# Ordering inside the vector-engine spectrum product of the Hyena long-convolution stage

A Trainium2 kernel in raw Bass, reviewed for correctness before it was run.

## The reference

~~~python
import math
import jax
import jax.numpy as jnp
from jax import lax
import numpy as np
D_MODEL = 1024
BATCH = 1
SEQ = 512
DEPTH = 2
GRID_W = 64
CTX_LEN = 256
EPS = 1e-6
RET_HEADS = 8
RET_DV = D_MODEL // RET_HEADS
RET_DK = RET_DV // 2
RET_CHUNK = 128
ROPE_BASE = 10000.0
CONF_WIDTH = D_MODEL // 2
CONF_TAPS = 31
HY_WIDTH = D_MODEL // 2
HY_ORDER = 2
HY_SHORT_TAPS = 3
HY_BANDS = 16
HY_EMB = 2 * HY_BANDS + 1
HY_HIDDEN = 64
HY_DECAY_SHORT_PCT = 0.3
HY_DECAY_LONG_PCT = 1.5
HY_DECAY_TARGET = 1e-2
PEER_HEADS = 8
PEER_NKEYS = 128
PEER_EXPERTS = PEER_NKEYS * PEER_NKEYS
PEER_DKEY = D_MODEL // PEER_HEADS
PEER_TOPK = 16
PEER_TOKEN_BLOCK = 128
N_BRANCH = 3
OFF_Q = 0
OFF_K = OFF_Q + RET_HEADS * RET_DK
OFF_V = OFF_K + RET_HEADS * RET_DK
OFF_G = OFF_V + RET_HEADS * RET_DV
OFF_CONF = OFF_G + RET_HEADS * RET_DV
OFF_HY = OFF_CONF + 2 * CONF_WIDTH
OFF_GATE = OFF_HY + (HY_ORDER + 1) * HY_WIDTH
IN_COLS = OFF_GATE + N_BRANCH * D_MODEL
kernel_name = "hybrid_retention_conformer_hyena_peer_dit"
def rms_norm(x, gain):
    xf = x.astype(jnp.float32)
    y = xf * lax.rsqrt(jnp.mean(xf * xf, axis=-1, keepdims=True) + EPS)
    return (y * gain.astype(jnp.float32)).astype(x.dtype)
def modulate(h, shift, scale):
    return h * (1 + scale) + shift
def adaln(cvec, w, b):
    m = (jax.nn.silu(cvec) @ w + b)[:, None, :]
    return jnp.split(m, 6, axis=-1)
def depthwise_conv(x, w, b):
    taps = w.shape[0]
    left = (taps - 1) // 2
    y = lax.conv_general_dilated(
        x, w[:, None, :].astype(x.dtype), window_strides=(1,),
        padding=[(left, taps - 1 - left)],
        dimension_numbers=('NWC', 'WIO', 'NWC'),
        feature_group_count=x.shape[-1])
    return y + b.astype(x.dtype)
def split_heads(a, d):
    return a.astype(jnp.float32).reshape(a.shape[0], a.shape[1], -1, d)
def grid_rope_angles(rows):
    rr, cc = jnp.meshgrid(jnp.arange(rows, dtype=jnp.float32),
                          jnp.arange(GRID_W, dtype=jnp.float32), indexing='ij')
    row = rr.reshape(-1)
    col = cc.reshape(-1)
    n_freq = RET_DK // 4
    inv = ROPE_BASE ** (-jnp.arange(n_freq, dtype=jnp.float32) / n_freq)
    ang = jnp.concatenate([row[:, None] * inv, col[:, None] * inv], axis=-1)
    return jnp.cos(ang), jnp.sin(ang)
def apply_rope(x, cos, sin):
    xp = x.reshape(x.shape[:-1] + (-1, 2))
    x0, x1 = xp[..., 0], xp[..., 1]
    c = cos[None, :, None, :]
    s = sin[None, :, None, :]
    return jnp.stack([x0 * c - x1 * s, x0 * s + x1 * c], axis=-1).reshape(x.shape)
def retention_chunkwise(q, k, v, log_g, s0):
    B, L, H, dk = q.shape
    dv = v.shape[-1]
    C = RET_CHUNK
    n = L // C
    qc = q.reshape(B, n, C, H, dk)
    kc = k.reshape(B, n, C, H, dk)
    vc = v.reshape(B, n, C, H, dv)
    idx = jnp.arange(C, dtype=jnp.float32)
    diff = idx[:, None] - idx[None, :]
    dmask = jnp.where(diff[None] >= 0,
                      jnp.exp(jnp.maximum(diff, 0.0)[None] * log_g[:, None, None]), 0.0)
    scores = jnp.einsum('bnihd,bnjhd->bnhij', qc, kc) * dmask
    intra = jnp.einsum('bnhij,bnjhe->bnihe', scores, vc)
    k_dec = kc * jnp.exp((C - 1 - idx)[:, None] * log_g[None, :])[:, :, None]
    chunk_kv = jnp.einsum('bnjhd,bnjhe->nbhde', k_dec, vc)
    g_chunk = jnp.exp(C * log_g)[None, :, None, None]
    def step(s, kv):
        return g_chunk * s + kv, s
    _, s_before = lax.scan(step, s0, chunk_kv)
    q_dec = qc * jnp.exp((idx + 1)[:, None] * log_g[None, :])[:, :, None]
    cross = jnp.einsum('bnihd,nbhde->bnihe', q_dec, s_before)
    return (intra + cross).reshape(B, L, H, dv)
def retention_final_states(k, v, log_g):
    L = k.shape[1]
    t = jnp.arange(L, dtype=jnp.float32)
    wf = jnp.exp((L - 1 - t)[:, None] * log_g[0][None, :])
    wb = jnp.exp(t[:, None] * log_g[1][None, :])
    s_f = jnp.einsum('blhd,lh,blhe->bhde', k, wf, v)
    s_b = jnp.einsum('blhd,lh,blhe->bhde', k, wb, v)
    return s_f, s_b
def bidir_retention(q, k, v, log_g, s0_f, s0_b):
    o_f = retention_chunkwise(q, k, v, log_g[0], s0_f)
    fl = lambda a: jnp.flip(a, axis=1)
    o_b = fl(retention_chunkwise(fl(q), fl(k), fl(v), log_g[1], s0_b))
    return o_f + o_b
def retention_branch(q, k, v, g, s0_f, s0_b, lp):
    o = bidir_retention(q, k, v, lp['log_g'], s0_f, s0_b)
    mu = jnp.mean(o, axis=-1, keepdims=True)
    var = jnp.mean(jnp.square(o - mu), axis=-1, keepdims=True)
    o = (o - mu) * lax.rsqrt(var + EPS)
    o = o.reshape(o.shape[0], o.shape[1], -1) * lp['ret_gn_g'].astype(jnp.float32)
    return (o.astype(g.dtype) * jax.nn.silu(g)) @ lp['w_br_ret']
def conformer_branch(pc, lp):
    a, b = jnp.split(pc, 2, axis=-1)
    h = depthwise_conv(a * jax.nn.sigmoid(b), lp['conf_dw_w'], lp['conf_dw_b'])
    hf = h.astype(jnp.float32)
    mu = jnp.mean(hf, axis=-1, keepdims=True)
    var = jnp.mean(jnp.square(hf - mu), axis=-1, keepdims=True)
    hn = (hf - mu) * lax.rsqrt(var + EPS) * lp['conf_ln_g'].astype(jnp.float32) + lp['conf_ln_b'].astype(jnp.float32)
    return jax.nn.silu(hn).astype(pc.dtype) @ lp['w_br_conf']
def hyena_filters(L, lp):
    f32 = jnp.float32
    t = jnp.arange(L, dtype=f32)
    t_norm = t / max(L - 1, 1)
    w_ang = 2.0 * math.pi * t / L
    bands = jnp.linspace(1e-4, HY_BANDS - 1, HY_BANDS, dtype=f32)
    feat = jnp.concatenate([t_norm[:, None], jnp.cos(w_ang[:, None] * bands),
                            -jnp.sin(w_ang[:, None] * bands)], axis=-1)
    freq = lp['hy_freq'].astype(f32)
    h = jnp.sin(freq * (feat @ lp['hy_w1'].astype(f32) + lp['hy_b1'].astype(f32)))
    h = jnp.sin(freq * (h @ lp['hy_w2'].astype(f32) + lp['hy_b2'].astype(f32)))
    h = (h @ lp['hy_w3'].astype(f32) + lp['hy_b3'].astype(f32)).reshape(L, HY_ORDER, 2, HY_WIDTH)
    deltas = jnp.abs(jnp.linspace(math.log(HY_DECAY_TARGET) / HY_DECAY_LONG_PCT,
                                  math.log(HY_DECAY_TARGET) / HY_DECAY_SHORT_PCT, HY_WIDTH, dtype=f32))
    window = jnp.exp(-t_norm[:, None] * deltas[None, :])
    h = h * window[:, None, None, :]
    h_fwd = h[:, :, 0]
    h_bwd = h[:, :, 1]
    taps = jnp.concatenate([h_fwd, jnp.zeros_like(h_fwd[:1]), jnp.flip(h_bwd[1:], axis=0)], axis=0)
    taps = taps * lax.rsqrt(jnp.sum(taps * taps, axis=0, keepdims=True) + EPS)
    return jnp.fft.rfft(taps, axis=0)
def hyena_branch(ph, filt_fft, lp):
    L = ph.shape[1]
    ph = depthwise_conv(ph, lp['hy_short_w'], lp['hy_short_b'])
    v, x1, x2 = jnp.split(ph, 3, axis=-1)
    z = v.astype(jnp.float32)
    bias = lp['hy_bias'].astype(jnp.float32)
    for o, gate in enumerate((x1, x2)):
        zf = jnp.fft.rfft(z, n=2 * L, axis=1)
        y = jnp.fft.irfft(zf * filt_fft[None, :, o, :], n=2 * L, axis=1)[:, :L]
        z = gate.astype(jnp.float32) * (y + z * bias[o])
    return z.astype(ph.dtype) @ lp['w_br_hy']
def mixer_block(p, s0_f, s0_b, rope, filt_fft, lp):
    q = split_heads(p[..., OFF_Q:OFF_K], RET_DK)
    k = split_heads(p[..., OFF_K:OFF_V], RET_DK) * RET_DK ** -0.5
    v = split_heads(p[..., OFF_V:OFF_G], RET_DV)
    if rope is not None:
        q = apply_rope(q, rope[0], rope[1])
        k = apply_rope(k, rope[0], rope[1])
    b_ret = retention_branch(q, k, v, p[..., OFF_G:OFF_CONF], s0_f, s0_b, lp)
    b_conf = conformer_branch(p[..., OFF_CONF:OFF_HY], lp)
    b_hy = hyena_branch(p[..., OFF_HY:OFF_GATE], filt_fft, lp)
    g_ret, g_conf, g_hy = jnp.split(jax.nn.sigmoid(p[..., OFF_GATE:]), N_BRANCH, axis=-1)
    return (g_ret * b_ret + g_conf * b_conf + g_hy * b_hy) @ lp['w_out']
def peer_ffn(h, w_q, sub_keys, u_tab, v_tab):
    B, L, D = h.shape
    T = B * L
    ht = h.reshape(T, D)
    q = (ht @ w_q).astype(jnp.float32).reshape(T, PEER_HEADS, 2, PEER_DKEY // 2)
    s = jnp.einsum('thpd,hpkd->thpk', q, sub_keys.astype(jnp.float32))
    s_top, i_top = lax.top_k(s, PEER_TOPK)
    cand_s = s_top[:, :, 0, :, None] + s_top[:, :, 1, None, :]
    cand_i = i_top[:, :, 0, :, None] * PEER_NKEYS + i_top[:, :, 1, None, :]
    best_s, best_j = lax.top_k(cand_s.reshape(T, PEER_HEADS, -1), PEER_TOPK)
    experts = jnp.take_along_axis(cand_i.reshape(T, PEER_HEADS, -1), best_j, axis=-1)
    gates = jax.nn.softmax(best_s, axis=-1)
    n_blk = T // PEER_TOKEN_BLOCK
    def expert_block(args):
        hb, eb, gb = args
        a = jnp.einsum('tkd,td->tk', u_tab[eb], hb)
        w = (jax.nn.gelu(a.astype(jnp.float32)) * gb).astype(hb.dtype)
        return jnp.einsum('tk,tkd->td', w, v_tab[eb])
    out = lax.map(expert_block, (ht.reshape(n_blk, PEER_TOKEN_BLOCK, D),
                                 experts.reshape(n_blk, PEER_TOKEN_BLOCK, -1),
                                 gates.reshape(n_blk, PEER_TOKEN_BLOCK, -1)))
    return out.reshape(B, L, D)
def setup_inputs(seed: int = 0) -> dict:
    key = jax.random.key(seed)
    ks = iter(jax.random.split(key, 40))
    def nrm(shape, scale):
        return jax.random.normal(next(ks), shape, jnp.float32) * scale
    D = D_MODEL
    hh = np.arange(RET_HEADS, dtype=np.float64)
    gamma0 = 1.0 - 2.0 ** (-5.0 - hh)
    base_logit = jnp.asarray(np.log(gamma0) - np.log1p(-gamma0), dtype=jnp.float32)
    return {
        'x': nrm((BATCH, SEQ, D), 1.0),
        'c': nrm((BATCH, D), 1.0),
        'ctx': nrm((BATCH, CTX_LEN, D), 1.0),
        'c_ctx': nrm((D,), 1.0),
        'ada_w': nrm((DEPTH, D, 6 * D), 0.5 * D ** -0.5),
        'ada_b': nrm((DEPTH, 6 * D), 0.02),
        'norm1_g': 1.0 + nrm((DEPTH, D), 0.02),
        'norm2_g': 1.0 + nrm((DEPTH, D), 0.02),
        'w_in': nrm((DEPTH, D, IN_COLS), D ** -0.5),
        'ret_decay_logit': base_logit + nrm((DEPTH, 2, RET_HEADS), 0.05),
        'ret_gn_g': 1.0 + nrm((DEPTH, RET_HEADS * RET_DV), 0.02),
        'w_br_ret': nrm((DEPTH, RET_HEADS * RET_DV, D), (RET_HEADS * RET_DV) ** -0.5),
        'conf_dw_w': nrm((DEPTH, CONF_TAPS, CONF_WIDTH), CONF_TAPS ** -0.5),
        'conf_dw_b': nrm((DEPTH, CONF_WIDTH), 0.02),
        'conf_ln_g': 1.0 + nrm((DEPTH, CONF_WIDTH), 0.02),
        'conf_ln_b': nrm((DEPTH, CONF_WIDTH), 0.02),
        'w_br_conf': nrm((DEPTH, CONF_WIDTH, D), CONF_WIDTH ** -0.5),
        'hy_short_w': nrm((DEPTH, HY_SHORT_TAPS, (HY_ORDER + 1) * HY_WIDTH), HY_SHORT_TAPS ** -0.5),
        'hy_short_b': nrm((DEPTH, (HY_ORDER + 1) * HY_WIDTH), 0.02),
        'hy_w1': nrm((DEPTH, HY_EMB, HY_HIDDEN), HY_EMB ** -0.5),
        'hy_b1': nrm((DEPTH, HY_HIDDEN), 0.02),
        'hy_freq': 1.0 + nrm((DEPTH, HY_HIDDEN), 0.1),
        'hy_w2': nrm((DEPTH, HY_HIDDEN, HY_HIDDEN), HY_HIDDEN ** -0.5),
        'hy_b2': nrm((DEPTH, HY_HIDDEN), 0.02),
        'hy_w3': nrm((DEPTH, HY_HIDDEN, 2 * HY_ORDER * HY_WIDTH), HY_HIDDEN ** -0.5),
        'hy_b3': nrm((DEPTH, 2 * HY_ORDER * HY_WIDTH), 0.02),
        'hy_bias': nrm((DEPTH, HY_ORDER, HY_WIDTH), 0.5),
        'w_br_hy': nrm((DEPTH, HY_WIDTH, D), HY_WIDTH ** -0.5),
        'w_out': nrm((DEPTH, D, D), D ** -0.5),
        'peer_wq': nrm((DEPTH, D, PEER_HEADS * PEER_DKEY), D ** -0.5),
        'peer_keys': nrm((DEPTH, PEER_HEADS, 2, PEER_NKEYS, PEER_DKEY // 2), (PEER_DKEY // 2) ** -0.5),
        'peer_u': nrm((DEPTH, PEER_EXPERTS, D), D ** -0.5),
        'peer_v': nrm((DEPTH, PEER_EXPERTS, D), 1.0),
        'final_g': 1.0 + nrm((D,), 0.02),
    }
def reference(x, c, ctx, c_ctx, ada_w, ada_b, norm1_g, norm2_g, w_in, ret_decay_logit, ret_gn_g,
              w_br_ret, conf_dw_w, conf_dw_b, conf_ln_g, conf_ln_b, w_br_conf, hy_short_w, hy_short_b,
              hy_w1, hy_b1, hy_freq, hy_w2, hy_b2, hy_w3, hy_b3, hy_bias, w_br_hy, w_out, peer_wq,
              peer_keys, peer_u, peer_v, final_g):
    L = x.shape[1]
    Lc = ctx.shape[1]
    ROWS = L // GRID_W
    rope = grid_rope_angles(ROWS)
    for l in range(DEPTH):
        last = l == DEPTH - 1
        lp = {
            'log_g': jax.nn.log_sigmoid(ret_decay_logit[l].astype(jnp.float32)),
            'ret_gn_g': ret_gn_g[l], 'w_br_ret': w_br_ret[l],
            'conf_dw_w': conf_dw_w[l], 'conf_dw_b': conf_dw_b[l],
            'conf_ln_g': conf_ln_g[l], 'conf_ln_b': conf_ln_b[l], 'w_br_conf': w_br_conf[l],
            'hy_short_w': hy_short_w[l], 'hy_short_b': hy_short_b[l],
            'hy_w1': hy_w1[l], 'hy_b1': hy_b1[l], 'hy_freq': hy_freq[l],
            'hy_w2': hy_w2[l], 'hy_b2': hy_b2[l], 'hy_w3': hy_w3[l], 'hy_b3': hy_b3[l],
            'hy_bias': hy_bias[l], 'w_br_hy': w_br_hy[l], 'w_out': w_out[l],
        }
        mod = adaln(c, ada_w[l], ada_b[l])
        mod_c = adaln(c_ctx[None, :], ada_w[l], ada_b[l])
        u_c = modulate(rms_norm(ctx, norm1_g[l]), mod_c[0], mod_c[1])
        if last:
            pk_c = u_c @ w_in[l][:, OFF_K:OFF_V]
            pv_c = u_c @ w_in[l][:, OFF_V:OFF_G]
        else:
            p_c = u_c @ w_in[l]
            pk_c = p_c[..., OFF_K:OFF_V]
            pv_c = p_c[..., OFF_V:OFF_G]
        s_f, s_b = retention_final_states(split_heads(pk_c, RET_DK) * RET_DK ** -0.5,
                                          split_heads(pv_c, RET_DV), lp['log_g'])
        u = modulate(rms_norm(x, norm1_g[l]), mod[0], mod[1])
        p = u @ w_in[l]
        x = x + mod[2] * mixer_block(p, s_f, s_b, rope, hyena_filters(L, lp), lp)
        x = x + mod[5] * peer_ffn(modulate(rms_norm(x, norm2_g[l]), mod[3], mod[4]),
                                  peer_wq[l], peer_keys[l], peer_u[l], peer_v[l])
        if not last:
            zero = jnp.zeros_like(s_f)
            ctx = ctx + mod_c[2] * mixer_block(p_c, zero, zero, None, hyena_filters(Lc, lp), lp)
            ctx = ctx + mod_c[5] * peer_ffn(modulate(rms_norm(ctx, norm2_g[l]), mod_c[3], mod_c[4]),
                                            peer_wq[l], peer_keys[l], peer_u[l], peer_v[l])
    return rms_norm(x, final_g)
_drawn_inputs = setup_inputs
def setup_inputs(seed=0):
    import zlib
    import numpy as np
    out = dict(_drawn_inputs(seed))
    spreads = {}
    factors = {'ret_gn_g': 3.674,
     'conf_dw_b': 2.823,
     'conf_ln_g': 3.759,
     'conf_ln_b': 3.597,
     'final_g': 2.863}
    for name, (base, spread) in spreads.items():
        noise = np.random.default_rng([zlib.crc32(name.encode()), seed]).standard_normal(out[name].shape)
        drawn = base * np.exp(spread * noise) if base else spread * noise
        out[name] = jnp.asarray(drawn.astype(out[name].dtype))
    for name, factor in factors.items():
        out[name] = (out[name] * factor).astype(out[name].dtype)
    return out
~~~

## The kernel before

This version failed with a data race:

~~~text
RaceCondition: Single-core race (core 0)
WRITE(arena) without proper synchronization with prior op READ(arena) which is DVE instruction #508, but this WRITE is only synchronized with DVE instructions through #507.
Prior Instruction I-3320 : DVE TensorTensor out=[dt.float32@arena_set+37008:[[38440, 128], [512, 2], [1, 256]]] in=[dt.float32@arena_set+16640:[[38440, 128], [512, 2], [1, 256]], dt.float32@arena_set+21112:[[38440, 128], [1024, 2], [1, 256]]] op=AluOpType.mult 
Current Instruction I-3322 : DVE TensorTensor out=[dt.float32@arena_set+16384:[[38440, 128], [1, 1024]]] in=[dt.float32@arena_set+16384:[[38440, 128], [1, 1024]], dt.float32@arena_set+20600:[[38440, 128], [1024, 2], [0, 2], [1, 256]]] op=AluOpType.mult 
~~~

Parts that the change does not touch are left out, as marked.

~~~python
import math
from contextlib import ExitStack
import numpy as np
import concourse.bass as bass
from concourse import mybir
F32 = mybir.dt.float32
U32 = mybir.dt.uint32
F32R = mybir.dt.float32r
ALU = mybir.AluOpType
ACT = mybir.ActivationFunctionType
AX = mybir.AxisListType
ds = bass.ds
P = 128
D = 1024
KC = D // P
SEQ, CTX = 512, 256
DEPTH = 2
EPS = 1e-6
GRID_W = 64
HEADS, DK, DV = 8, 64, 128
TAPS, HALF = 31, 15
CW = HW = 512
CT4 = CW // P
EMB, HID = 33, 64
NK = 128
TOPK = 16
NMIX, NQ = 92, 8
LOW = -3.0e38
# ... lines 29 to 34 left out
NPAR = _at
class Count:
    def __init__(self, nc, stack, name):
        self.sem = stack.enter_context(nc.semaphore(name))
# ... lines 39 to 43 left out
def build(nc, xT, cT, ctxT, final_g, ada, mix, peer_u, peer_uv, peer_rows, peer_v, par, hw1, hw2, hw3, keys, k_mats, k_rope,
          k_dec, k_decc, k_feat_x, k_feat_c, k_win_x, k_win_c, k_dft_x, k_dft_c, out):
    stack = ExitStack()
    with stack:
        M0 = -(-(14208 + NPAR + 265) // 8) * 8
        kept = stack.enter_context(nc.sbuf_tensor("kept", [P, M0], F32))
        sb_at = nc.sbuf_base - 4 * M0
        arena = stack.enter_context(nc.sbuf_tensor("arena", [P, 53200 - M0], F32))
        ps = stack.enter_context(nc.psum_tensor("psum", [P, 8, 512], F32))
        spec_d = nc.dram_tensor("spec_scratch", (2, 2, P, 4 * 2 * 512), F32, kind="Internal").ap()
        gate_d = nc.dram_tensor("gate_scratch", (NK, P, SEQ), F32, kind="Internal").ap()
        ctx_rows_d = nc.dram_tensor("ctx_rows_scratch", (2, P, D), F32, kind="Internal").ap()
        ctx_ids_d = nc.dram_tensor("ctx_ids_scratch", (2, P, P), U32, kind="Internal").ap()
        ctx_gates_d = nc.dram_tensor("ctx_gates_scratch", (2, P, P), F32, kind="Internal").ap()
# ... lines 58 to 99 left out
        T_OF = {"X": SEQ, "C": CTX}
# ... lines 101 to 117 left out
        SEG = {"X": 0, "C": 1}
# ... lines 119 to 377 left out
        def stage_filters(l, s):
            L = T_OF[s]
# ... lines 380 to 400 left out
            MAGIC, TWO_PI = 12582912.0, 2.0 * math.pi
            HI = float(np.float32(6.28125))
            LO = TWO_PI - HI
# ... lines 404 to 535 left out
        def stage_norm(s, norm, dst, rs):
            T = T_OF[s]
# ... lines 538 to 569 left out
        def places(s):
            T = T_OF[s]
# ... lines 572 to 745 left out
        def stage_retention(s, m):
# ... lines 747 to 749 left out
            NJ = len(tiles)
            BANKS = (0, 1, 6)
# ... lines 752 to 771 left out
            SC = DK ** -0.5
# ... lines 773 to 920 left out
        def stage_conformer(s, m):
            T = m["T"]
# ... lines 923 to 967 left out
                        act.wait_ge(blocks_done.sem, blocks_done.at(4 * i + (k + 1)))
                        act.wait_ge(bank_free.sem, bank_free.at(4 * i + (k + 1)))
                        act.activation(tmp[:, k, :], ps[:, k, 0:T], ACT.Sigmoid).then_inc(gate_ready.sem, 1)
                    for c in range(12):
                        last = act.activation(hs[:, c, :], m["hp"][:, c, 0:T], ACT.Identity, scale=short_w[:, c:c + 1],
                                              bias=short_b[:, c:c + 1])
                    last.then_inc(short_begun.sem, 1)
                    with act.Fori(0, 3) as i:
                        for k in (0, 2):
                            gate(i, k)
                    gate(3, 0)
                    act.wait_ge(dve_a.sem, dve_a.at(2))
                    act.activation(sq, hc, ACT.Square).then_inc(act_a.sem, 1)
                    act.wait_ge(pe_a.sem, pe_a.at(2))
                    act.activation(rs, ps[:, 5, 0:T], ACT.Sqrt, bias=eps).then_inc(root_ready.sem, 1)
                    gate(3, 2)
                    act.wait_ge(dve_a.sem, dve_a.at(3))
                    act.activation(sg, hc, ACT.Sigmoid).then_inc(act_a.sem, 1)
                @block.vector
                def _(dve):
                    def merge(i, k):
                        dve.wait_ge(blocks_done.sem, blocks_done.at(4 * i + (k + 1)))
                        dve.wait_ge(gate_ready.sem, gate_ready.at(2 * i + (k + 1) // 2))
                        dve.tensor_tensor(mg[:, ds(2 * T * i + (k // 2) * T, T)], ps[:, k, 0:T], tmp[:, k - 1, :], ALU.mult)\
                           .then_inc(bank_free.sem, 2)
                    def taps(first, n):
                        for tap in range(n):
                            dve.drain()
                            for c in range(CT4):
                                dve.scalar_tensor_tensor(hc[:, c, :], cp_flat[:, ds(first + (tap + c * step), T)],
                                                         w[:, ds(first + (tap + c * TAPS), 1)], hc[:, c, :], ALU.mult, ALU.add)
                    def short_tap(tap):
                        for c in range(12):
                            dve.scalar_tensor_tensor(hs[:, c, :], m["hp"][:, c, tap:tap + T], short_w[:, tap * 12 + c:tap * 12 + c + 1],
                                                     hs[:, c, :], ALU.mult, ALU.add)
                    for c in range(CT4):
                        dve.tensor_scalar(hc[:, c, :], m["cp"][:, c, 0:T], w[:, c * TAPS:c * TAPS + 1], b[:, c:c + 1], ALU.mult, ALU.add)
                    taps(1, 3)
                    with dve.Fori(0, 3) as i:
                        taps(9 * i + 4, 5)
                        merge(i, 1)
                        taps(9 * i + 9, 4)
                        merge(i, 3)
                    dve.drain().then_inc(dve_a.sem, 1)
                    merge(3, 1)
                    dve.wait_ge(pe_a.sem, pe_a.at(1))
                    dve.tensor_tensor(hc, hc, ps[:, 4, 0:T].unsqueeze(1).broadcast_to([P, 4, T]), ALU.subtract).then_inc(dve_a.sem, 1)
                    dve.wait_ge(short_begun.sem, short_begun.at(1))
                    short_tap(1)
                    dve.wait_ge(root_ready.sem, root_ready.at(1))
                    dve.reciprocal(rs, rs)
                    dve.drain()
                    dve.tensor_tensor(hc, hc, rs.unsqueeze(1).broadcast_to([P, 4, T]), ALU.mult)
                    dve.drain()
                    for c in range(CT4):
                        last = dve.tensor_scalar(hc[:, c, :], hc[:, c, :], lng[:, c:c + 1], lnb[:, c:c + 1], ALU.mult, ALU.add)
                    last.then_inc(dve_a.sem, 1)
                    merge(3, 3)
                    short_tap(2)
                    dve.wait_ge(act_a.sem, act_a.at(2))
                    dve.tensor_tensor(hc, hc, sg, ALU.mult)
            consts_in.add(16)
            pe_a.add(2)
            root_ready.add(1)
            act_a.add(2)
            dve_a.add(3)
            gate_ready.add(8)
            short_begun.add(1)
            streamed(16, 16)
        HYENA_ADDS = 54
        def stage_hyena(s, m, beside=False):
            T, nt = m["T"], m["nt"]
            ne, K2 = nt // 2, T // 2
            a = m["rest"]
            hs = area(a, 12, T)
            sums = [area(a + 6144 + 1024 * ne * odd, ne, 2, 512) for odd in range(2)]
            cross = area(a + 10240, 2, 2, 256)
            pair = area(M0 + 16384, 2, 2, 256)
            spec = [[m["hp_flat"][:, 2048 * k:2048 * k + 2048] for k in range(ne)],
                    [area(M0 + 10240, 2048), m["hp_flat"][:, 0:2048]]]
            odd_s = area(M0 + 14336, 2, 2, 256)
            ztm = m["hp_flat"][:, 4096:4096 + nt * 512].rearrange("p (a b) -> p a b", b=512)
            fwd, k_dft = m["fwd"], m["k_dft"]
            inv = area(M0 + 12288, ne, 4, K2)
            bias = par_of("hbias")
            z = hs[:, 0:4, :]
            bufs = [area(6144, D), area(7168, D), area(M0 + 17408, D), area(M0 + 15360, D)]
            adds_of = shares(HYENA_ADDS, 18)
            def half(u):
                return slice(256 * (u % 2), 256 * (u % 2) + 256)
            with nc.Block() as block:
                if beside:
                    @block.gpsimd
                    def _(pool):
                        pool.wait_ge(ctx_in.sem, ctx_in.at(32))
                        gather_ctx(pool, peer_v, bufs, 0, HYENA_ADDS)
                @block.scalar
                def _(act):
                    def keep(u):
                        act.wait_ge(pe_a.sem, pe_a.at(u + 1))
                        for b in range(ne):
                            last = act.activation(ztm[:, 2 * b:2 * b + 2, half(u)], ps[:, b, :].rearrange("p (n c) -> p n c", c=256), ACT.Copy)
                        last.then_inc(act_a.sem, 1)
                    def keep_odd(u):
                        for k in range(ne):
                            f = ne * u + k
                            act.wait_ge(pe_b.sem, pe_b.at(f + 1))
                            if f >= 2:
                                act.wait_ge(dve_b.sem, dve_b.at(f - 1))
                            act.activation(odd_s[:, f % 2], ps[:, 5 + 2 * (f % 2), :].rearrange("p (r c) -> p r c", r=2), ACT.Copy)                               .then_inc(odd_out.sem, 1)
                    if beside:
                        act.activation(ctx_weight, ctx_weight, ACT.Gelu_apprx_tanh).then_inc(ctx_gelu.sem, 1)
                    keep(0)
                    keep(1)
                    keep_odd(0)
                    keep_odd(1)
                    keep(2)
                    keep_odd(2)
                    keep(3)
                    keep_odd(3)
                @block.sync
                def _(sp):
                    if beside:
                        sp.dma_start(ctx_id, ctx_ids_d[1]).then_inc(ctx_in.sem, 16)
                        sp.dma_start(ctx_gate, ctx_gates_d[1]).then_inc(ctx_in.sem, 16)
                    sp.dma_start(m["hp_flat"][:, 0:nt * 1024], spec_d[SEG[s], 0, :, 0:nt * 1024]).then_inc(gates_in[0].sem, 16)
                    sp.dma_start(inv.rearrange("p a b c -> p (a b c)"), k_dft[1]).then_inc(consts_in.sem, 16)
                    sp.dma_start(spec[1][0], spec_d[SEG[s], 1, :, 0:2048]).then_inc(gates_in[1].sem, 16)
                    if ne > 1:
                        sp.wait_ge(spectrum_read.sem, spectrum_read.at(1))
                        sp.dma_start(spec[1][1], spec_d[SEG[s], 1, :, 2048:4096]).then_inc(gates_in[1].sem, 16)
                @block.tensor
                def _(pe):
                    def turn(u):
                        if u >= 1:
                            pe.wait_ge(act_a.sem, act_a.at(u))
                        if u >= 2:
                            pe.wait_ge(hyena_out.sem, hyena_out.at(2 * u - 2))
                        for n in range(nt):
                            for c in range(2):
                                x = z[:, 2 * (u % 2) + c, :].rearrange("p (m q) -> p q m", q=2)[:, n // ne, (n % ne) * P:(n % ne + 1) * P]
                                at = (n % 2) * 256 + c * P
                                last = pe.transpose(ps[:, n // 2, at:at + P], x, ident)
                        last.then_inc(pe_a.sem, 1)
                    def forward(u):
                        pe.wait_ge(act_a.sem, act_a.at(u + 1))
                        for k in range(ne):
                            f = ne * u + k
                            if f >= 2:
                                pe.wait_ge(dve_b.sem, dve_b.at(f - 1))
                            for odd in range(2):
                                for r in range(2):
                                    for e in range(ne):
                                        n = ne * odd + e
                                        last = pe.matmul(ps[:, 4 + 2 * (f % 2) + odd, 256 * r:256 * r + 256],
                                                         fwd[:, n, r, k * P:(k + 1) * P], ztm[:, n, half(u)],
                                                         start=e == 0, stop=e == ne - 1)
                            last.then_inc(pe_b.sem, 1)
                    def inverse(u):
                        pe.wait_ge(dve_c.sem, dve_c.at(u + 1))
                        if u >= 1:
                            pe.wait_ge(hyena_out.sem, hyena_out.at(2 * u))
                        for c in range(2):
                            at = 256 * (u % 2) + c * P
                            for odd in range(2):
                                for k in range(ne):
                                    for r in range(2):
                                        last = pe.matmul(ps[:, 2 + c, odd * K2:(odd + 1) * K2], sums[odd][:, k, r, at:at + P],
                                                         inv[:, k, 2 * odd + r, :], start=k == r == 0, stop=(k, r) == (ne - 1, 1))
                            last.then_inc(pe_c.sem, 1)
                    pe.wait_ge(consts_in.sem, consts_in.at(0))
                    turn(0)
                    forward(0)
                    turn(1)
                    forward(1)
                    pe.wait_ge(consts_in.sem, consts_in.at(16))
                    inverse(0)
                    turn(2)
                    forward(2)
                    inverse(1)
                    turn(3)
                    forward(3)
                    inverse(2)
                    inverse(3)
                @block.vector
                def _(dve):
                    def adds(n):
                        if beside:
                            ctx_adds(dve, bufs, 0, *adds_of[n])
                    def combine(u, k):
                        f = ne * u + k
                        if u == 0 and k == 0:
                            dve.wait_ge(gates_in[0].sem, gates_in[0].at(16))
                        if u == 2:
                            dve.wait_ge(gates_in[1].sem, gates_in[1].at(16 * k + 16))
                        h = spec[u // 2][k].rearrange("p (q r c) -> p q r c", q=2, r=2)
                        h_re, h_im = h[:, :, 0, half(u)], h[:, :, 1, half(u)]
                        dve.wait_ge(pe_b.sem, pe_b.at(f + 1))
                        dve.wait_ge(odd_out.sem, odd_out.at(f + 1))
                        even, odd = ps[:, 4 + 2 * (f % 2), :].rearrange("p (r c) -> p r c", r=2), odd_s[:, f % 2]
                        dve.tensor_tensor(pair[:, 0], even, odd, ALU.add)
                        dve.tensor_tensor(pair[:, 1], even, odd, ALU.subtract).then_inc(dve_b.sem, 1)
                        dve.drain()
                        dve.tensor_tensor(cross[:, :, 0, :], pair[:, :, 1, :], h_im, ALU.mult)
                        dve.tensor_tensor(cross[:, :, 1, :], pair[:, :, 0, :], h_im, ALU.mult)
                        dve.tensor_tensor(pair, pair, h_re.unsqueeze(2).broadcast_to([P, 2, 2, 256]), ALU.mult)
                        dve.drain()
                        dve.tensor_tensor(pair[:, :, 0, :], pair[:, :, 0, :], cross[:, :, 0, :], ALU.subtract)
                        dve.tensor_tensor(pair[:, :, 1, :], pair[:, :, 1, :], cross[:, :, 1, :], ALU.add)
                        dve.drain()
                        dve.tensor_tensor(sums[0][:, k, :, half(u)], pair[:, 0], pair[:, 1], ALU.add)
                        last = dve.tensor_tensor(sums[1][:, k, :, half(u)], pair[:, 0], pair[:, 1], ALU.subtract)
                        if k == ne - 1:
                            last.then_inc(dve_c.sem, 1)
                        elif u == 1:
                            last.then_inc(spectrum_read.sem, 1)
                    def finish(u, first):
                        o = u // 2
                        for c in range(2):
                            at = 2 * (u % 2) + c
                            dve.wait_ge(pe_c.sem, pe_c.at(2 * u + c + 1))
                            zc = z[:, at, :]
                            pairs = zc.rearrange("p (m q) -> p m q", q=2)
                            dve.scalar_tensor_tensor(pairs, pairs, bias[:, 4 * o + at:4 * o + at + 1],
                                                     ps[:, 2 + c, 0:T].rearrange("p (q m) -> p m q", q=2), ALU.mult, ALU.add)
                            dve.drain()
                            dve.tensor_tensor(zc, zc, hs[:, 4 * o + 4 + at, :], ALU.mult).then_inc(hyena_out.sem, 1)
                            adds(first + c)
                    if beside:
                        dve.memset(ctx_out, 0.0)
                        dve.wait_ge(ctx_in.sem, ctx_in.at(32))
                        dve.wait_ge(ctx_gelu.sem, ctx_gelu.at(1))
                        dve.tensor_tensor(ctx_weight, ctx_weight, ctx_gate, ALU.mult)
                        dve.drain()
                    adds(0)
                    combine(0, 0)
                    adds(1)
                    if ne > 1:
                        combine(0, 1)
                        adds(2)
                    combine(1, 0)
                    adds(3)
                    finish(0, 4)
                    if ne > 1:
                        combine(1, 1)
                        adds(6)
                    combine(2, 0)
                    adds(7)
                    finish(1, 8)
                    if ne > 1:
                        combine(2, 1)
                        adds(10)
                    combine(3, 0)
                    adds(11)
                    finish(2, 12)
                    if ne > 1:
                        combine(3, 1)
                        adds(14)
                    adds(15)
                    finish(3, 16)
            consts_in.add(16)
            if beside:
                ctx_in.add(32)
                ctx_gelu.add(1)
                counted_ctx(bufs, HYENA_ADDS)
            gates_in[0].add(16)
            gates_in[1].add(16 * ne)
            pe_a.add(4)
            pe_b.add(4 * ne)
            pe_c.add(8)
            act_a.add(4)
            odd_out.add(4 * ne)
            spectrum_read.add(ne - 1)
            dve_b.add(4 * ne)
            dve_c.add(4)
            hyena_out.add(8)
        def stage_merge_others(s, m, beside=False):
            T = m["T"]
            z = area(m["rest"], 12, T)[:, 0:4, :]
            tmp = area(m["rest"] + 6144, 4, T)
            part = area(m["rest"] + 8192, 4, T)
            mg = m["merged"].rearrange("p a t -> p (a t)")
            u_hi, u_lo, hi2 = m["merge_split"]
            hc_hi, hc_lo, z_hi, z_lo = m["branch_split"]
            bufs = [area(6144, D), area(7168, D), area(M0 + 24696, D), area(M0 + 25720, D)]
            with nc.Block() as block:
                if beside:
                    @block.gpsimd
                    def _(pool):
                        gather_ctx(pool, peer_v, bufs, HYENA_ADDS, P)
                @block.sync
                def _(sp):
                    load_ahead(sp, 24)
                @block.tensor
                def _(pe):
                    def merge_block(i, n):
                        k, c, kind = n % 4, n // 3, n % 3
                        pe.wait_ge(block_lo.sem, block_lo.at(12 * i + (n + 1)))
                        w = (hi2[:, k % 2, :], ring_lo[:, k, :])
                        def product(bank, x, first):
                            for j in range(len(x[0])):
                                at = slice((first + j) * P, (first + j + 1) * P)
                                last = pe_products(pe, ps[:, bank, 0:T], [v[:, at] for v in w], [v[j] for v in x],
                                                   j == 0, j == len(x[0]) - 1)
                            return last
                        def chunks(hi, lo):
                            return [[v[:, j, :] for j in range(v.shape[1])] for v in (hi, lo)]
                        if kind < 2:
                            pe.wait_ge(bank_free.sem, bank_free.at(12 * i + (3 * c + 1)))
                            last = product(2 * (c % 2) + kind, chunks(u_hi, u_lo), 0)
                        else:
                            if c == 0 and n == 2:
                                pe.wait_ge(dve_a.sem, dve_a.at(3))
                            product(4 + 2 * (c % 2), chunks(hc_hi, hc_lo), 0)
                            last = product(5 + 2 * (c % 2), chunks(z_hi, z_lo), 4)
                        last.then_inc(blocks_done.sem, 1)
                    pe.wait_ge(dve_a.sem, dve_a.at(1))
                    with pe.Fori(0, 2) as i:
                        for n in range(12):
                            merge_block(i, n)
                @block.scalar
                def _(act):
                    def gate(i, n):
                        if n % 3 < 2:
                            c, kind = n // 3, n % 3
                            act.wait_ge(blocks_done.sem, blocks_done.at(12 * i + (n + 1)))
                            act.activation(tmp[:, 2 * (c % 2) + kind, :], ps[:, 2 * (c % 2) + kind, 0:T], ACT.Sigmoid)\
                               .then_inc(gate_ready.sem, 1)
                    act_round(act, m["u"], u_hi)
                    act_round_block(act, hi2, 0, 0, 0)
                    act_round(act, m["hc"], hc_hi)
                    act_round(act, z, z_hi)
                    for i in range(2):
                        for n in range(12):
                            if 12 * i + n < 23:
                                act_round_block(act, hi2, 12 * i, 0, n + 1)
                            gate(i, n)
                @block.vector
                def _(dve):
                    def merge(i, c):
                        dve.wait_ge(gate_ready.sem, gate_ready.at(8 * i + (2 * c + 2)))
                        dve.wait_ge(blocks_done.sem, blocks_done.at(12 * i + (3 * c + 3)))
                        for r in range(2):
                            dve.tensor_tensor(part[:, 2 * (c % 2) + r, :], ps[:, 4 + 2 * (c % 2) + r, 0:T], tmp[:, 2 * (c % 2) + r, :], ALU.mult)
                        dve.drain()
                        dve.tensor_tensor(part[:, 2 * (c % 2), :], part[:, 2 * (c % 2), :], part[:, 2 * (c % 2) + 1, :], ALU.add)
                        dve.drain()
                        x = mg[:, ds(4 * T * i + c * T, T)]
                        dve.tensor_tensor(x, x, part[:, 2 * (c % 2), :], ALU.add).then_inc(bank_free.sem, 3)
                    dve_rest(dve, m["u"], u_hi, u_lo, 0)
                    dve_rest_block(dve, hi2, 0, 0)
                    dve_rest(dve, m["hc"], hc_hi, hc_lo, 8)
                    dve_rest(dve, z, z_hi, z_lo, 12)
                    for i in range(2):
                        for n in range(12):
                            if 12 * i + n < 23:
                                dve_rest_block(dve, hi2, 12 * i, n + 1)
                            if n % 3 == 2:
                                merge(i, n // 3)
                            if beside:
                                at = HYENA_ADDS + 3 * (12 * i + n)
                                ctx_adds(dve, bufs, HYENA_ADDS, at, at + 3)
                    if beside:
                        ctx_adds(dve, bufs, HYENA_ADDS, HYENA_ADDS + 72, P)
            if beside:
                counted_ctx(bufs, P - HYENA_ADDS)
            gate_ready.add(16)
            act_a.add(16)
            dve_a.add(3)
            block_hi.add(24)
            block_lo.add(24)
            streamed(24, 24)
        def stage_linear(s, x, split, evacuate):
            T = T_OF[s]
            x_hi, x_lo, hi2 = split
            with nc.Block() as block:
                @block.sync
                def _(sp):
                    load_ahead(sp, 8)
                @block.tensor
                def _(pe):
                    pe.wait_ge(dve_a.sem, dve_a.at(1))
                    pe_split_linear(pe, hi2, 0, 0, 8, (x_hi, x_lo), T)
                @block.scalar
                def _(act):
                    act_round(act, x, x_hi)
                    skewed(act, 8, lambda j, k: act_round_block(act, hi2, j, 0, k), lambda i, k: None, False, False)
                @block.vector
                def _(dve):
                    def keep(i, k):
                        dve.wait_ge(blocks_done.sem, blocks_done.at(4 * i + (k + 1)))
                        evacuate(dve, i, k).then_inc(bank_free.sem, 1)
                    dve_rest(dve, x, x_hi, x_lo, 0)
                    skewed(dve, 8, lambda j, k: dve_rest_block(dve, hi2, j, k), keep, False, False)
            act_a.add(KC)
            dve_a.add(1)
            block_hi.add(8)
            block_lo.add(8)
            streamed(8, 8)
        mod_flat = mod.rearrange("p a b -> p (a b)")
        def stage_out(s, m):
            T = T_OF[s]
            def add(dve, i, k):
                x = res_flat[s][:, ds(4 * T * i + k * T, T)]
                gate = mod_flat[:, ds(8 * i + (2 * (16 + k) + SEG[s]), 1)]
                return dve.scalar_tensor_tensor(x, ps[:, k, 0:T], gate, x, ALU.mult, ALU.add)
# ... lines 1374 to 1386 left out
        TOK = SEQ + CTX
# ... lines 1388 to 1392 left out
        DENSE = 3
        TD = DENSE * P
        GATHERED = {0: [("X", 3), ("C", 0)], 1: [("X", 3)]}
# ... lines 1396 to 1403 left out
        def stage_select(l, s, with_ada):
            T = T_OF[s]
# ... lines 1406 to 1408 left out
            CHUNKS = 32
# ... lines 1410 to 1423 left out
            PAIRS = 7 * TOPK
# ... lines 1425 to 1771 left out
        def stage_experts(l):
            G = len(GATHERED[l])
            NBUF = 4
            PER = 4
# ... lines 1776 to 1996 left out
        def choose(l, s):
            stage_norm(s, 1, ht[s], area(small, T_OF[s]))
            def keep(dve, i, k):
                T = T_OF[s]
# ... lines 2001 to 2079 left out
def kernel(x, c, ctx, c_ctx, ada_w, ada_b, norm1_g, norm2_g, w_in, ret_decay_logit, ret_gn_g, w_br_ret, conf_dw_w,
# ... lines 2081 to 2084 left out
    A = np.asarray
# ... lines 2086 to 2131 left out
    args = {n: nc.dram_tensor("in_" + n, a.shape, mybir.dt.from_np(a.dtype), kind="ExternalInput").ap()
            for n, a in arrays.items()}
    out = nc.dram_tensor("out_0", (P, KC * SEQ), F32, kind="ExternalOutput").ap()
# ... lines 2135 to 2139 left out
~~~

## The change

The Hyena stage multiplies the even/odd spectra of its input by the stored filter spectra on the vector engine, using one `pair` tile in place and one `cross` tile for the imaginary products. The change adds two drains to `combine`. One separates the previous call's last reads of `pair` from the new sums written into it. The other separates the two `cross` products, which read `pair`, from the in-place multiply by `h_re`.

~~~diff
--- before.py
+++ after.py
@@ -1164,13 +1164,15 @@
                         h_re, h_im = h[:, :, 0, half(u)], h[:, :, 1, half(u)]
                         dve.wait_ge(pe_b.sem, pe_b.at(f + 1))
                         dve.wait_ge(odd_out.sem, odd_out.at(f + 1))
                         even, odd = ps[:, 4 + 2 * (f % 2), :].rearrange("p (r c) -> p r c", r=2), odd_s[:, f % 2]
+                        dve.drain()
                         dve.tensor_tensor(pair[:, 0], even, odd, ALU.add)
                         dve.tensor_tensor(pair[:, 1], even, odd, ALU.subtract).then_inc(dve_b.sem, 1)
                         dve.drain()
                         dve.tensor_tensor(cross[:, :, 0, :], pair[:, :, 1, :], h_im, ALU.mult)
                         dve.tensor_tensor(cross[:, :, 1, :], pair[:, :, 0, :], h_im, ALU.mult)
+                        dve.drain()
                         dve.tensor_tensor(pair, pair, h_re.unsqueeze(2).broadcast_to([P, 2, 2, 256]), ALU.mult)
                         dve.drain()
                         dve.tensor_tensor(pair[:, :, 0, :], pair[:, :, 0, :], cross[:, :, 0, :], ALU.subtract)
                         dve.tensor_tensor(pair[:, :, 1, :], pair[:, :, 1, :], cross[:, :, 1, :], ALU.add)
~~~

## The check

The check is the build for the chip, then a run in the instruction-level simulator with its race detector on. The run must end, and the outputs must be finite and agree with the reference within bounds. The ways it can end:

A. it passes
B. a data race: two accesses to the same memory (SBUF, PSUM or DRAM) that nothing orders, a PSUM bank conflict among them
C. a semaphore race: a wait that different increments can meet, or an increment or clear that is not ordered with a wait and can change what the wait sees
D. deadlock or hang: instructions wait on each other for ever, whether the build finds the cycle, the simulator stops, or the run times out
E. NaN or inf turns up in an output or on the way
F. wrong values: finite, but they differ from the reference by more than the check allows
G. a read of memory that was never written or still holds another tile's data, or an access out of bounds
H. the build refuses the kernel: no space, an operand or instruction that the hardware rules do not allow, or a check of the builder such as low-precision accumulation
I. the chip stops the program with an error

## The review, before the run

The detector counts a write after a read on the same vector engine as a race when neither a drain nor a covering wait lies between them. The report names #508, the first `cross` product, against the in-place write of `pair`. It did not name the two interleaved `cross` writes, so overlap is judged by exact addresses.

**`pair`, `cross` in `combine`.**
- The new leading drain orders the previous call's `sums` reads before `pair[:, 0]` and `pair[:, 1]` are rewritten. This matters where one `combine` is followed directly by another, for example `combine(0, 0)` by `combine(0, 1)`, or by `combine(1, 0)` when `ne` is 1.
- The existing drain orders those sums before the `cross` reads.
- The new second drain orders both `cross` reads before `pair` is multiplied in place.
- The next drains cover the subtract/add on disjoint `r` halves and the final `sums` reads.
- `cross` is rewritten only several drains after its last read. No undrained pair is left here.

**`odd_s` and banks 4 to 7.** `dve_b` is raised by the subtract, the last reader of `even` and `odd`. ACT and PE wait `dve_b.at(f - 1)` for `f >= 2`, so slot `f % 2` is free. DVE has already waited `odd_out`, so ACT's read of the odd bank is covered too. DVE and ACT read different banks.

**`sums`.** `combine(2, .)` rewrites half 0 after `finish(0)` has waited `pe_c` 1 and 2, which end `inverse(0)`. `combine(3, .)` follows `finish(1)`. Safe for `ne` 1 and 2.

**Banks 0 to 3, `ztm`, `z`.**
- `turn(u)` waits `act_a.at(u)`.
- `keep(u)` waits `pe_a`, which PE raises after `forward(u - 2)`.
- `inverse(u)` waits `hyena_out.at(2 * u)`.
- `turn(2)` and `turn(3)` wait `hyena_out` 2 and 4, so they see finished `z`.
- `finish` drains between its two writes of `zc`.

**Deadlock.** For `ne` = 2, `forward(1)` needs `dve_b` 1 and 2, from `combine(0, 0)` and `combine(0, 1)`. `inverse(0)` needs `dve_c` 1. `turn(2)` needs `finish(0)`, which needs `inverse(0)`. `forward(2)` needs `dve_b` 3 and 4. `forward(3)` needs 5 and 6, both available before `finish(2)` waits. The `ne` = 1 order closes as well. Drains wait on no other engine.

**Counts.** Totals agree: `pe_b`, `odd_out` and `dve_b` 4·`ne`, `pe_c` and `hyena_out` 8, `dve_c` 4, `spectrum_read` `ne - 1`. The side work is 54 adds in 18 shares, all 18 called for `ne` = 2. The merge stage then does 72 + 2, which reaches 128.

**Layout and numerics.** `pair` at 16384..17408 lies between the two gather buffers at 15360 and 17408. `inv` ends at 14336, where `odd_s` begins. The complex product has the right signs, and `finish` computes `(z*bias + y)*gate`. DVE takes one PSUM operand per instruction, because ACT copies the odd half to SBUF. The drains change no values.

**Least trusted place.** For `ne` = 2, `gates_in[1]` serves two DMAs. DVE waits 16 for `spec[1][0]` in `combine(2, 0)`, but the second load is issued after `combine(1, 0)` and may already have added 16. The Trainium skill's DMA page, "DMA: Bandwidth & Descriptors", warns that two DMAs in flight on one semaphore make an intermediate value ambiguous. Both come from SP, and the first is issued at the start of the block, long before the second. Wrong data is therefore unlikely, and the remaining question is whether the checker accepts the shared count.

The other open point is code after the reported race: `ctx_adds`, `gather_ctx`, selection and experts, whose bodies are not shown. In the visible merge stage, `part` alternates by `c % 2` with drains between, and `x` is updated once per block.

The defect reported and its twin at the call boundary are both closed, and no other unordered access shows in the visible code.

A 0.57, B 0.14, C 0.12, D 0.03, E 0.02, F 0.07, G 0.03, H 0.01, I 0.01

Forecast: A

## The result

The version failed with a semaphore race.

~~~text
SemaphoreRace: DVE (I-9036) waits for semaphore $135 gates_loaded_1 >= 64, which can be met by SP (I-8702) (incremented it to 64) and also by SP (I-8704) (incremented it to 80): on hardware the wait may pass after either.
~~~

## The repair

A later version passed the same check. Against the failing version:

~~~diff
--- before.py
+++ after.py
@@ -1089,19 +1089,19 @@
                 def _(sp):
                     if beside:
                         sp.dma_start(ctx_id, ctx_ids_d[1]).then_inc(ctx_in.sem, 16)
                         sp.dma_start(ctx_gate, ctx_gates_d[1]).then_inc(ctx_in.sem, 16)
                     sp.dma_start(m["hp_flat"][:, 0:nt * 1024], spec_d[SEG[s], 0, :, 0:nt * 1024]).then_inc(gates_in[0].sem, 16)
                     sp.dma_start(inv.rearrange("p a b c -> p (a b c)"), k_dft[1]).then_inc(consts_in.sem, 16)
                     sp.dma_start(spec[1][0], spec_d[SEG[s], 1, :, 0:2048]).then_inc(gates_in[1].sem, 16)
                     if ne > 1:
                         sp.wait_ge(spectrum_read.sem, spectrum_read.at(1))
-                        sp.dma_start(spec[1][1], spec_d[SEG[s], 1, :, 2048:4096]).then_inc(gates_in[1].sem, 16)
+                        sp.dma_start(spec[1][1], spec_d[SEG[s], 1, :, 2048:4096]).then_inc(gates_in[0].sem, 16)
                 @block.tensor
                 def _(pe):
                     def turn(u):
                         if u >= 1:
                             pe.wait_ge(act_a.sem, act_a.at(u))
                         if u >= 2:
                             pe.wait_ge(hyena_out.sem, hyena_out.at(2 * u - 2))
                         for n in range(nt):
                             for c in range(2):
@@ -1152,20 +1152,22 @@
                 @block.vector
                 def _(dve):
                     def adds(n):
                         if beside:
                             ctx_adds(dve, bufs, 0, *adds_of[n])
                     def combine(u, k):
                         f = ne * u + k
                         if u == 0 and k == 0:
                             dve.wait_ge(gates_in[0].sem, gates_in[0].at(16))
-                        if u == 2:
-                            dve.wait_ge(gates_in[1].sem, gates_in[1].at(16 * k + 16))
+                        if u == 2 and k == 0:
+                            dve.wait_ge(gates_in[1].sem, gates_in[1].at(16))
+                        if u == 2 and k == 1:
+                            dve.wait_ge(gates_in[0].sem, gates_in[0].at(32))
                         h = spec[u // 2][k].rearrange("p (q r c) -> p q r c", q=2, r=2)
                         h_re, h_im = h[:, :, 0, half(u)], h[:, :, 1, half(u)]
                         dve.wait_ge(pe_b.sem, pe_b.at(f + 1))
                         dve.wait_ge(odd_out.sem, odd_out.at(f + 1))
                         even, odd = ps[:, 4 + 2 * (f % 2), :].rearrange("p (r c) -> p r c", r=2), odd_s[:, f % 2]
                         dve.drain()
                         dve.tensor_tensor(pair[:, 0], even, odd, ALU.add)
                         dve.tensor_tensor(pair[:, 1], even, odd, ALU.subtract).then_inc(dve_b.sem, 1)
                         dve.drain()
@@ -1226,20 +1228,20 @@
                         combine(3, 1)
                         adds(14)
                     adds(15)
                     finish(3, 16)
             consts_in.add(16)
             if beside:
                 ctx_in.add(32)
                 ctx_gelu.add(1)
                 counted_ctx(bufs, HYENA_ADDS)
-            gates_in[0].add(16)
-            gates_in[1].add(16 * ne)
+            gates_in[0].add(16 * ne)
+            gates_in[1].add(16)
             pe_a.add(4)
             pe_b.add(4 * ne)
             pe_c.add(8)
             act_a.add(4)
             odd_out.add(4 * ne)
             spectrum_read.add(ne - 1)
             dve_b.add(4 * ne)
             dve_c.add(4)
             hyena_out.add(8)
~~~

## Which parts matter

Each of these was run through the same check:

- only the part of the repair at lines 1098 to 1098 (from `sp.dma_start(spec[1][1], spec_d[SEG[s], 1, :, 2048:4096]).then_inc(gat`) of the failing version: deadlocked ("DeadlockException: Deadlock detected! / simulate(): machine quiescent with 37 timeline(s) still parked — deadlock: /   core 0 I-8581: parked on SemWait { wait: SyncWait { sync_type: semaphore, id: 152, ant_name: Some("ctx_rows_free"), wait_mode: sem_ge_imm, wait_value: Some(159), wait_reg: None }, receive_overhead_ns: 8 }")
- only the part of the repair at lines 1161 to 1162 (from `if u == 2:`) of the failing version: failed with a semaphore race, as before
- only the part of the repair at lines 1235 to 1236 (from `gates_in[0].add(16)`) of the failing version: failed with a semaphore race, as before
- the repair without its part at lines 1098 to 1098 (from `sp.dma_start(spec[1][1], spec_d[SEG[s], 1, :, 2048:4096]).then_inc(gat`) of the failing version: failed with a semaphore race, as before
- the repair without its part at lines 1161 to 1162 (from `if u == 2:`) of the failing version: deadlocked ("DeadlockException: Deadlock detected! / simulate(): machine quiescent with 37 timeline(s) still parked — deadlock: /   core 0 I-8581: parked on SemWait { wait: SyncWait { sync_type: semaphore, id: 152, ant_name: Some("ctx_rows_free"), wait_mode: sem_ge_imm, wait_value: Some(159), wait_reg: None }, receive_overhead_ns: 8 }")
- the repair without its part at lines 1235 to 1236 (from `gates_in[0].add(16)`) of the failing version: deadlocked ("DeadlockException: Deadlock detected! / simulate(): machine quiescent with 5 timeline(s) still parked — deadlock: /   core 0 I-14207: parked on SemWait { wait: SyncWait { sync_type: semaphore, id: 165, ant_name: Some("hidden_ready"), wait_mode: sem_ge_imm, wait_value: Some(5), wait_reg: None }, receive_overhead_ns: 0 }")

## Why

**The fault.** Two DMAs in `stage_hyena` raise one semaphore, and the vector engine waits for the lower of the two values. The SP block issues:

- `sp.dma_start(spec[1][0], spec_d[SEG[s], 1, :, 0:2048]).then_inc(gates_in[1].sem, 16)`
- under `if ne > 1:`, after `sp.wait_ge(spectrum_read.sem, spectrum_read.at(1))`, `sp.dma_start(spec[1][1], spec_d[SEG[s], 1, :, 2048:4096]).then_inc(gates_in[1].sem, 16)`

The reader is `dve.wait_ge(gates_in[1].sem, gates_in[1].at(16 * k + 16))`, under `if u == 2:`.

**Arithmetic.** The tool gives values 64 and 80, so the semaphore stood at 48 when the block began. The first load takes it to 64 and the second to 80. `combine(2, 0)` waits for 48 + 16 = 64. `combine(2, 1)` would wait for 80, so the reported wait is the one with `k` = 0.

**Order of events.** The second load is held only by `spectrum_read`, which `combine(1, 0)` raises through `elif u == 1:`. In DVE code order, `finish(0, 4)` and `combine(1, 1)` still stand between that increment and `combine(2, 0)`. SP can therefore issue the second load before DVE reaches its wait. Neither SP nor DVE waits for the first load before then. The wait for 64 can thus be met by either load. With `ne` = 1 there is no second load and no such race.

The two added drains play no part, and the faulty lines are unchanged by the diff. The earlier run stopped on the data race at I-3322, before this report.

**The repair.** The second load now raises `gates_in[0]`. That semaphore's first 16 was awaited by DVE in `combine(0, 0)`, before `combine(1, 0)` raised `spectrum_read`, so before the second load could be issued. Each wait now has one load that can meet it: `gates_in[0].at(16)`, `gates_in[1].at(16)` and `gates_in[0].at(32)`. This is a cure, because the wait for 16 on `gates_in[1]` now implies that `spec[1][0]` has landed.

**Which parts decide.** Line 1098 removes the race: without it the race returns, and neither other part alone clears it. The other two parts keep the counts matched.

- **Lines 1161 to 1162.** Without them `combine(2, 1)` still waits for 32 on `gates_in[1]`. The only increment left in the block is the 16 from the first load, issued earlier, so DVE stops there. The printed waiter, on `ctx_rows_free`, is one of 37 parked timelines and most likely sits behind DVE through the context adds, whose code is left out.
- **Lines 1235 to 1236.** Without them the bookkeeping credits `gates_in[1]` with 32 when 16 arrived. A later wait on it would ask for 16 too many. The run deadlocks with `hidden_ready` parked.

**Not settled.** The evidence does not show which later wait hangs in that last run, or how the semaphore came to stand at 48. The body of `Count` is left out; that `at` adds to a running base is inferred from the values.

## On a chip

It could do harm: the Trainium skill's DMA page says that when two DMAs in flight share a semaphore, the later one's early engine completions can fill the count, so the wait passes before the earlier one has fully landed. Here `combine(2, 0)` could then read parts of `spec[1][0]` that have not arrived. The first load is issued much earlier, so this may be rare; no chip run is shown.

## The review in hindsight

The review named the cause and chose another letter. It called `gates_in[1]` the least trusted place, named both DMAs, the wait of 16 in `combine(2, 0)` and the second load issued after `combine(1, 0)`, and cited the right skill page. It then gave C only 0.12.

The step that went wrong is: "Both come from SP, and the first is issued at the start of the block, long before the second. Wrong data is therefore unlikely, and the remaining question is whether the checker accepts the shared count." It let issue order and likely timing stand in for an ordering. The same skill page says completion is not FIFO per issuing engine.

The question was answerable from the code. Between the two `dma_start` lines SP waits only on `spectrum_read`. On the DVE side, the only waits on `gates_in[1]` in `stage_hyena` sit under `if u == 2:`, after `combine(1, 0)` has released the second load. No printed line puts the first load's completion before the second's increment, so the ambiguity was certain for `ne` = 2 rather than an open point.

The review's finding that the drains close the `pair` hazards agrees with the later version, which keeps them and passes.

## What to carry to other kernels

When two DMAs raise the same semaphore and a wait asks for the lower of the two values, check that something waits for the first one's full count before the second can be issued; issue order on one queue does not do this. If the consumer waits for the two separately and no such wait exists, move one DMA to a semaphore of its own, or to one whose whole earlier count is already awaited on the path that releases it. When an increment moves, move its waits and its running totals too: here each omission turned the race into a deadlock. A fix for one reported race may simply let the run reach the next fault in lines it did not touch.
